# A change to a kernel

A Trainium2 kernel in Tile. Each change is traced through the code before it is run; then its result is given, and at the end why.

## The inputs

From the reference program:

~~~python
D_MODEL = 1024
BATCH = 1
SEQ = 2048
DEPTH = 2
D_MIX = D_MODEL
GLA_HEADS = 4
GLA_DK = 64
GLA_DV = 128
GLA_WIDTH = GLA_HEADS * GLA_DV
GLA_KEY_WIDTH = GLA_HEADS * GLA_DK
GLA_GATE_RANK = 16
GLA_GATE_TEMP = 16.0
GLA_CHUNK = 64
MLA_HEADS = 4
MLA_NOPE = 128
MLA_ROPE = 64
MLA_QK = MLA_NOPE + MLA_ROPE
MLA_DV = 128
MLA_WIDTH = MLA_HEADS * MLA_DV
MLA_Q_RANK = 256
MLA_KV_RANK = 128
ROPE_THETA = 10000.0
Q_BLOCK = 128
EPS = 1e-6
IN_SPLITS = (GLA_KEY_WIDTH, GLA_KEY_WIDTH, GLA_WIDTH, GLA_GATE_RANK, GLA_WIDTH,
             MLA_Q_RANK, MLA_KV_RANK, MLA_ROPE, MLA_WIDTH)
D_IN = sum(IN_SPLITS)
kernel_name = "hymba_gla_mla_hybrid_trunk"
_drawn_inputs = setup_inputs
def setup_inputs(seed: int = 0) -> dict:
    key = jax.random.key(seed)
    ks = jax.random.split(key, 16)
    f32 = jnp.float32
    def w(k, shape, fan_in):
        return jax.random.normal(k, shape, f32) * (fan_in ** -0.5)
    def gain(k, shape):
        return 1.0 + 0.02 * jax.random.normal(k, shape, f32)
    x = jax.random.normal(ks[0], (BATCH, SEQ, D_MODEL), f32)
    offsets = jax.random.randint(ks[1], (BATCH, 1), 0, 1024, dtype=jnp.int32)
    positions = offsets + jnp.arange(SEQ, dtype=jnp.int32)[None, :]
    return {
        "x": x,
        "positions": positions,
        "norm_g": gain(ks[2], (DEPTH, D_MODEL)),
        "w_in": w(ks[3], (DEPTH, D_MODEL, D_IN), D_MODEL),
        "w_gla_gate_up": w(ks[4], (DEPTH, GLA_GATE_RANK, GLA_KEY_WIDTH), GLA_GATE_RANK),
        "b_gla_gate": 0.01 * jax.random.normal(ks[5], (DEPTH, GLA_KEY_WIDTH), f32),
        "gla_norm_g": gain(ks[6], (DEPTH, GLA_DV)),
        "mla_q_norm_g": gain(ks[7], (DEPTH, MLA_Q_RANK)),
        "w_uq": w(ks[8], (DEPTH, MLA_Q_RANK, MLA_HEADS * MLA_QK), MLA_Q_RANK),
        "mla_kv_norm_g": gain(ks[9], (DEPTH, MLA_KV_RANK)),
        "w_ukv": w(ks[10], (DEPTH, MLA_KV_RANK, MLA_HEADS * (MLA_NOPE + MLA_DV)), MLA_KV_RANK),
        "q_head_g": gain(ks[11], (DEPTH, MLA_QK)),
        "k_head_g": gain(ks[12], (DEPTH, MLA_QK)),
        "w_out": w(ks[13], (DEPTH, D_MIX, D_MODEL), D_MIX),
    }
def setup_inputs(seed=0):
    import zlib
    import numpy as np
    out = dict(_drawn_inputs(seed))
    spreads = {}
    factors = {'b_gla_gate': 8.0,
     'gla_norm_g': 4.583,
     'mla_q_norm_g': 8.0,
     'mla_kv_norm_g': 8.0,
     'q_head_g': 8.0,
     'k_head_g': 8.0}
    for name, (base, spread) in spreads.items():
        noise = np.random.default_rng([zlib.crc32(name.encode()), seed]).standard_normal(out[name].shape)
        drawn = base * np.exp(spread * noise) if base else spread * noise
        out[name] = __import__('jax').numpy.asarray(drawn.astype(out[name].dtype))
    for name, factor in factors.items():
        out[name] = (out[name] * factor).astype(out[name].dtype)
    return out
~~~

## The kernel

This version passes the check below. Parts that the changes do not touch are left out, as marked.

~~~python
import math
from contextlib import ExitStack
import numpy as np
import concourse.bass as bass
import concourse.tile as tile
from concourse import mybir
from concourse._compat import with_exitstack
F32 = mybir.dt.float32
F32R = mybir.dt.float32r
I32 = mybir.dt.int32
AF = mybir.ActivationFunctionType
ALU = mybir.AluOpType
AX = mybir.AxisListType
PSUM = bass.MemoryType.PSUM
DRAM = bass.MemoryType.DRAM
P = 128
S = 2048
D = 1024
NT = S // P
KT = D // P
DEPTH = 2
HEADS = 4
EPS = 1e-6
# ... lines 24 to 26 left out
QD = 512
NQD = S // QD
NTP = 3
NQ = 4
NSTG = 3
NYC = 10
QPOS = [(0, 3), (1, 1), (1, 3), (2, 1), (2, 3), (3, 0)] + [(p, b) for p in range(3, 7) for b in (1, 3)] + [(7, 0), (7, 1)]
PRE = (2, 4, 5, 6)
PACE = [(-1.0, 0.151, 5.4, 2.1, 2, 10),
        (-0.6, 0.162, 1.8, 6.2, 3, 8)]
PEO = {mybir.EngineType.PE}
BOOT = {mybir.EngineType.PE, mybir.EngineType.Activation, mybir.EngineType.DVE}
# ... lines 39 to 46 stand in the diff
        nc.sync.dma_start(out=o, in_=i)
    cp = ctx.enter_context(tc.tile_pool(name="cp", bufs=1))
    lp = ctx.enter_context(tc.tile_pool(name="lp", bufs=2))
    up = ctx.enter_context(tc.tile_pool(name="up", bufs=NUNITS))
    hp = ctx.enter_context(tc.tile_pool(name="hp", bufs=2))
    dp = ctx.enter_context(tc.tile_pool(name="dp", bufs=1, space=DRAM))
    cst = cp.tile([P, C_KEPT], F32, name="cst")
    ident = cst[:, C_ID:C_ID + P]
    mask = cst[:, C_MASK:C_MASK + P]
    gmask = cst[:, C_GM:C_GM + P]
    tri_r = cp.tile([P, P], F32R, name="tri_r")
    ind = cst[:, C_IND:C_IND + 2]
    ones = cp.tile([P, 2], F32, name="ones")
# ... lines 60 to 65 left out
    x0 = xT.rearrange("(k p) s -> p k s", p=P)
    xd = [dp.tile([P, 4, KT, P], F32, name=f"xd{q}") for q in range(NQD)]
    sd = [dp.tile([P, QD], F32, name=f"sd{q}") for q in range(NQD)]
    gd = [dp.tile([P, 512], F32, name=f"gd{t}") for t in range(NT)]
    yd = [dp.tile([P, KT, QD], F32, name=f"yd{q}") for q in range(NQD)]
    qd = [dp.tile([P, HEADS, 2, 192], F32, name=f"qd{g}") for g in range(NG)]
    def unit(shape, dt, name):
        return up.tile(shape, dt, tag="u", name=name)
    def tr(o, i):
        k = i.shape[0]
        T.transpose(o, i, ident[:k, :k])
    def mm3(o, lh, ll, rh, rl, start, stop):
        T.matmul(o, lhsT=lh, rhs=rh, start=start, stop=False)
        T.matmul(o, lhsT=lh, rhs=rl, start=False, stop=False)
        T.matmul(o, lhsT=ll, rhs=rh, start=False, stop=stop)
    def rsq(pool, v, n, y, tag, bufs=2):
        l = pool.tile([P, n], F32, tag=tag + "l", name="rl", bufs=bufs)
        A.activation(out=l, in_=v, func=AF.Ln)
        y0 = pool.tile([P, n], F32, tag=tag + "y", name="ry", bufs=bufs)
        A.activation(out=y0, in_=l, func=AF.Exp, scale=-0.5)
        q = pool.tile([P, n], F32, tag=tag + "q", name="rq", bufs=bufs)
        V.tensor_tensor(out=q, in0=y0, in1=y0, op=ALU.mult)
        V.tensor_tensor(out=q, in0=q, in1=v, op=ALU.mult)
        V.tensor_scalar(out=q, in0=q, scalar1=-0.5, scalar2=1.5, op0=ALU.mult, op1=ALU.add)
        V.tensor_tensor(out=y, in0=y0, in1=q, op=ALU.mult)
    def addeps(v):
        V.tensor_scalar(out=v, in0=v, scalar1=EPS, scalar2=None, op0=ALU.add)
    def logsig(pool, z, n, tag, bufs=2, a=None):
        if a is None:
            a = pool.tile([P, n], F32, tag=tag, name="ls_a", bufs=bufs)
        A.activation(out=a, in_=z, func=AF.Abs)
        A.activation(out=a, in_=a, func=AF.Exp, scale=-1.0)
        A.activation(out=a, in_=a, func=AF.Ln, bias=1.0)
        V.scalar_tensor_tensor(out=a, in0=z, scalar=0.0, in1=a, op0=ALU.min, op1=ALU.subtract)
        return a
    def silu(pool, z, tag, a=None, r=None, m=None):
        if r is None:
            a = logsig(pool, z, 512, tag, a=a)
            A.activation(out=a, in_=a, func=AF.Exp)
# ... lines 105 to 117 stand in the diff
    tc.keep_in_program_order(A.preload_act_table_set("natural_log_exp_and_others"))
    pos_i = sin.rearrange("p t c -> p (t c)")[0:NT, 0:P].bitcast(I32)
    pos_f = cos.rearrange("p t c -> p (t c)")[0:NT, 0:P]
    def rotary(pool, ps):
        tr(ps[:, 0:NT], pos_f)
        pos = pool.tile([P, NT], F32, name="pos", bufs=1)
        V.tensor_copy(pos, ps[:, 0:NT])
        ang = pool.tile([P, NT, 32], F32, tag="osn", name="ang")
        V.tensor_tensor(out=ang, in0=pos.unsqueeze(2).broadcast_to([P, NT, 32]),
                        in1=cst[:, C_IF:C_IF + 32].unsqueeze(1).broadcast_to([P, NT, 32]), op=ALU.mult)
        kk = pool.tile([P, NT, 32], F32, tag="osn", name="kk")
        magic = 1.5 * 2.0 ** 23
        V.tensor_scalar(out=kk, in0=ang, scalar1=float(np.float32(1.0 / (2 * math.pi))), scalar2=magic,
                        op0=ALU.mult, op1=ALU.add)
        V.tensor_scalar(out=kk, in0=kk, scalar1=-magic, scalar2=None, op0=ALU.add)
        rest = 2 * math.pi
        for i in range(5):
# ... lines 135 to 137 left out
            else:
                c = float(np.float32(rest))
            V.scalar_tensor_tensor(out=ang, in0=kk, scalar=-c, in1=ang, op0=ALU.mult, op1=ALU.add)
            rest -= c
        lim = 3.1415925
        V.tensor_scalar(out=ang, in0=ang, scalar1=lim, scalar2=-lim, op0=ALU.min, op1=ALU.max)
        V.tensor_scalar(out=kk, in0=ang, scalar1=-1.0, scalar2=None, op0=ALU.mult)
        V.tensor_tensor(out=kk, in0=ang, in1=kk, op=ALU.max)
        V.tensor_scalar(out=kk, in0=kk, scalar1=-1.0, scalar2=math.pi / 2, op0=ALU.mult, op1=ALU.add)
        A.activation(out=cos, in_=kk, func=AF.Sin)
        tc.keep_in_program_order(A.activation(out=sin, in_=ang, func=AF.Sin))
        tc.keep_in_program_order(A.preload_act_table_set("natural_log_exp_and_others"))
        V.tensor_scalar(out=nsin, in0=sin, scalar1=-1.0, scalar2=None, op0=ALU.mult)
    def rope(eng, pool, o, i, n, c, s, ns, tag, u=None):
        if u is None:
            u = pool.tile([P, n, 64], F32, tag=tag, name="ropeu", bufs=1)
        c2 = c.unsqueeze(2).broadcast_to([P, n, 2, 32])
        eng.tensor_tensor(out=u.rearrange("p n (a b) -> p n a b", a=2),
                          in0=i.rearrange("p n (a b) -> p n a b", a=2), in1=c2, op=ALU.mult)
        w = pool.tile([P, n, 64], F32, tag=tag + "w", name="ropew", bufs=1)
        eng.tensor_tensor(out=w[:, :, 0:32], in0=i[:, :, 32:64], in1=ns, op=ALU.mult)
# ... lines 159 to 190 stand in the diff
            tc.keep_in_program_order(A.activation(out=w, in_=w3, func=AF.Copy))
            tc.keep_in_program_order(V.tensor_tensor(out=w[64:96, :], in0=w3[64:96, :], in1=w[64:96, :].bitcast(F32),
                                                     op=ALU.subtract))
        r["finish_w3"] = finish_w3
        def finish():
            sc = 192.0 ** -0.5
            tc.keep_in_program_order(V.tensor_tensor(out=r["gqk"], in0=qk2[:, 0:1], in1=qk2[:, 1:2], op=ALU.mult))
            tc.keep_in_program_order(V.tensor_scalar(out=r["gqk"], in0=r["gqk"], scalar1=sc, scalar2=None, op0=ALU.mult))
            tc.keep_in_program_order(V.tensor_scalar(out=r["gqr"], in0=r["gqr"], scalar1=sc, scalar2=None, op0=ALU.mult))
        r["finish"] = finish
    def wchunk(stage, kk, src, cols, n, name, scale, lo=None, us=None, halves=(0, 1)):
        us, pieces = wpieces(stage, kk, src, cols, n, name, scale, lo, us, halves)
        for load, split in pieces:
            load()
            split()
        return us
    def wpieces(stage, kk, src, cols, n, name, scale, lo=None, us=None, halves=(0, 1)):
# ... lines 208 to 211 left out
        def load(half, k0):
            if k0 == 0:
                for part in "hl":
                    us[part, half] = unit([P, 4, n], F32R, f"{name}_{part}{half}")
            st = sts[half, k0] = stage(half, k0)
            r0 = half * 512 + k0 * P
            if laid:
                dma(st, src[:, half * 4 + k0:half * 4 + k0 + kk, :])
                return
            for c, c_src, w in cols:
                dma(st[:, :, c:c + w], src[r0:r0 + kk * P, c_src:c_src + w].rearrange("(k p) c -> p k c", p=P))
        def split(half, k0):
            st = sts.pop((half, k0))
            hi, ll = us["h", half][:, k0:k0 + kk, :], us["l", half][:, k0:k0 + kk, :]
            if scale[0] == "rows":
                for k in range(kk):
                    g = scale[1][:, half * 4 + k0 + k:half * 4 + k0 + k + 1]
                    if lo is G and k % 2 == 1:
                        G.tensor_scalar(out=st[:, k, :], in0=st[:, k, :], scalar1=g, scalar2=None, op0=ALU.mult)
                        A.activation(out=hi[:, k, :], in_=st[:, k, :], func=AF.Copy)
                        G.tensor_tensor(out=ll[:, k, :], in0=st[:, k, :], in1=hi[:, k, :].bitcast(F32),
                                        op=ALU.subtract)
                        continue
                    A.activation(out=hi[:, k, :], in_=st[:, k, :], func=AF.Copy, scale=g)
                    V.scalar_tensor_tensor(out=ll[:, k, :], in0=st[:, k, :], scalar=g,
                                           in1=hi[:, k, :].bitcast(F32), op0=ALU.mult, op1=ALU.subtract)
            elif half == 0 and lo is V:
                A.activation(out=hi, in_=st, func=AF.Copy, scale=scale[1])
                V.scalar_tensor_tensor(out=ll, in0=st, scalar=scale[1], in1=hi.bitcast(F32),
                                       op0=ALU.mult, op1=ALU.subtract)
            else:
                if half == 0:
                    A.activation(out=st, in_=st, func=AF.Copy, scale=scale[1])
                A.activation(out=hi, in_=st, func=AF.Copy)
                lo.tensor_tensor(out=ll, in0=st, in1=hi.bitcast(F32), op=ALU.subtract)
        keys = [(half, k0) for half in halves for k0 in range(0, 4, kk)]
        return us, [(lambda i=i: load(*i), lambda i=i: split(*i)) for i in keys]
    def split_small(stage, src, n, g, hi, lo):
        sv = stage()[:, 0:n]
        dma(sv, src)
        A.activation(out=hi, in_=sv, func=AF.Copy, scale=g)
        V.scalar_tensor_tensor(out=lo, in0=sv, scalar=g, in1=hi.bitcast(F32), op0=ALU.mult, op1=ALU.subtract)
    def wk(us, k, n):
        return us["h", k // 4][:, k % 4, 0:n], us["l", k // 4][:, k % 4, 0:n]
    smalls = [{} for _ in range(DEPTH)]
    wi, wo = {}, {}
    COLS = {"mi": (w_mi, 464), "qk": (w_qk, 512), "v": (w_v, 512), "gt": (w_gt, 512), "mg": (w_mg, 512)}
    def pool_stage(pool, kk, tag="stg", bufs=3):
        return lambda n: (lambda half, k0: pool.tile([P, kk, 512], F32, tag=tag, name="stg", bufs=bufs)[:, :, 0:n])
    def wi_pieces(l, which, stage, kk=2, lo=None):
        src, n = COLS[which]
        wi[which], pieces = wpieces(stage, kk, src[l], None, n, f"w{which}{l}", ("rows", smalls[l]["g8"]),
                                    lo)
        return pieces
    def load_wi(l, which, wp):
        for load, split in wi_pieces(l, which, pool_stage(wp, 2)(COLS[which][1])):
            load()
# ... lines 269 to 276 left out
    def block(o, hT, us, n, ins=None):
        for k in range(KT):
            wh, wl = wk(us, k, n)
            mm3(o[:, 0:n], hT[:, 0, k, :], hT[:, 1, k, :], wh, wl, k == 0, k == KT - 1)
            for f in (ins or {}).get(k, ()):
                f()
    def open_work(st, l):
        wp = st.enter_context(tc.tile_pool(name=f"wp{l}", bufs=2, reuse_waits="tile"))
        pp = st.enter_context(tc.tile_pool(name=f"pp{l}", bufs=1, space=PSUM, reuse_waits="tile"))
        return wp, pp
    def acc(pp, name):
        return pp.tile([P, 512], F32, tag="acc", name=name, bufs=4)
    def gps(pp, shape, name):
        return pp.tile(shape, F32, tag="g", name=name, bufs=3)
    def x_tile(wp, name):
        return wp.tile([P, D], F32, tag="x", name=name, bufs=3)
    def hT_tile(name):
        return hp.tile([P, 2, KT, P], F32R, tag="hT", name=name)
    def x_src(l, t):
        return xt[t] if l == 0 else xd[t // 4][:, t % 4]
    def split_x(xs, hT, half, lo=None):
        ks = slice(half * 4, half * 4 + 4)
# ... lines 299 to 311 stand in the diff
    def pass1(l, wp, pp, w1, lat, hT01):
        sm = smalls[l]
        lr = w1.tile([P, 2, 3, 32], F32R, name="lr", bufs=1)
        Z = w1.tile([P, 2, 256], F32, name="Z", bufs=1)
        V.memset(lr.bitcast(F32), 0.0)
        V.memset(lr[:, :, 0:3:2, 16:17].bitcast(F32), 1.0)
        V.memset(Z, 0.0)
        lrTs, las, gts, lns, ops, qks, vps, glas = ({} for _ in range(8))
        xs, sss, hTs = {}, {}, dict(hT01)
        def prep_x(t):
            xs[t] = x_tile(wp, "xt")
            for ks in ((slice(0, 512), slice(512, 1024)) if l == 0 and t == 0 else (slice(0, D),)):
                dma(xs[t][:, ks], x_src(l, t).rearrange("p k c -> p (k c)")[:, ks])
        def prep_h(t, half):
# ... lines 326 to 345 stand in the diff
            V.tensor_scalar(out=lt[:, 0:3:2, 0:16], in0=mi[:, 448:464].unsqueeze(1).broadcast_to([P, 2, 16]),
                            scalar1=r, scalar2=None, op0=ALU.mult)
            V.scalar_tensor_tensor(out=lt[:, 1, 0:16], in0=mi[:, 448:464], scalar=r, in1=lt[:, 0, 0:16].bitcast(F32),
                                   op0=ALU.mult, op1=ALU.subtract)
            v = v3[:, t, :]
            jk = w1.tile([P, 256], F32, tag="jk", name="jk", bufs=1)
            A.activation(out=jk, in_=mi[:, 0:256], func=AF.Square, scale=1.0 / 16.0, accum_out=v[:, 0:1])
            A.activation(out=jk[:, 0:128], in_=mi[:, 256:384], func=AF.Square, scale=128.0 ** -0.5,
                         accum_out=v[:, 1:2])
            A.activation(out=jk[:, 128:192], in_=mi[:, 384:448], func=AF.Square, scale=192.0 ** -0.5,
                         accum_out=v[:, 2:3])
            V.tensor_scalar(out=v, in0=v, scalar1=rt[:, t, 2:3], scalar2=EPS, op0=ALU.mult, op1=ALU.add)
            r2 = w1.tile([P, 2], F32, name="r2")
            rsq(w1, v[:, 0:2], 2, r2, "lr2")
            V.tensor_scalar(out=r2, in0=r2, scalar1=r, scalar2=None, op0=ALU.mult)
            ln = w1.tile([P, 512], F32, tag="vs", name="ln")
            V.tensor_scalar(out=ln[:, 0:256], in0=mi[:, 0:256], scalar1=r2[:, 0:1], scalar2=None, op0=ALU.mult)
            V.tensor_scalar(out=ln[:, 256:384], in0=mi[:, 256:384], scalar1=r2[:, 1:2], scalar2=None, op0=ALU.mult)
            V.scalar_tensor_tensor(out=kpe[:, t, :], in0=mi[:, 384:448], scalar=r, in1=sm["gkr"],
                                   op0=ALU.mult, op1=ALU.mult)
            lns[t] = ln
        def lat_t(t):
            ps = gps(pp, [P, 4, P], "tp")
            ln = lns.pop(t)
# ... lines 370 to 372 left out
        def gates_a(t):
            ps = gps(pp, [P, 4, P], "tp")
            tr(ps[0:96, 0, :], lr[:, t % 2].rearrange("p a b -> p (a b)").bitcast(F32))
            lrT = w1.tile([96, P], F32R, name="lrT", bufs=1)
            A.activation(out=lrT, in_=ps[0:96, 0, :], func=AF.Copy)
            lrTs[t] = lrT
        def gates_b(t):
            lg = gps(pp, [P, 512], "lg")
            T.matmul(lg[:, 0:256], lhsT=lrTs.pop(t), rhs=sm["w3"], start=True, stop=True)
            la = logsig(w1, lg[:, 0:256], 256, "la", 1)
            lah = w1.tile([P, 2, 256], F32R, name="lah", bufs=1)
            A.activation(out=lah[:, 0, :], in_=la, func=AF.Copy)
            V.tensor_tensor(out=lah[:, 1, :], in0=la, in1=lah[:, 0, :].bitcast(F32), op=ALU.subtract)
            las[t] = la, lah
        def gates_c(t):
            la, lah = las.pop(t)
            bp = gps(pp, [P, 512], "bp")
            for i in range(2):
                T.matmul(bp[:, 0:256], lhsT=tri_r, rhs=lah[:, i, :], start=(i == 0), stop=(i == 1))
            for p in range(2):
                T.matmul(bp[:, 256 + 2 * p:258 + 2 * p], lhsT=la[:, p * P:(p + 1) * P], rhs=ind,
                         start=True, stop=True)
            ep = w1.tile([P, 256], F32, name="ep", bufs=1)
            en = w1.tile([P, 256], F32, name="en", bufs=1)
            es = w1.tile([P, 2, 2], F32, name="es", bufs=3)
            A.activation(out=ep, in_=bp[:, 0:256], func=AF.Exp)
            A.activation(out=en, in_=bp[:, 0:256], func=AF.Exp, scale=-1.0)
            A.activation(out=es, in_=bp[:, 256:260].rearrange("p (a b) -> p a b", a=2), func=AF.Exp)
            gts[t] = ep, en, es
        e2p = [None]
        def gla_b(t, qk):
            ep, en, es = gts.pop(t)
            qkp = w1.tile([P, 512], F32, name="qkp", bufs=1)
# ... lines 406 to 410 left out
            if t > 0:
                dd = w1.tile([P, 2], F32, name="dd")
                V.tensor_tensor(out=dd, in0=es[:, :, 0], in1=e2p[0], op=ALU.mult)
                Tt = w1.tile([P, 2, 256], F32, name="Tt", bufs=1)
# ... lines 415 to 417 left out
                Tr = wp.tile([P, 2, 2, 256], F32R, tag="x", name="Tr", bufs=3)
                A.activation(out=Tr[:, 0], in_=Tt, func=AF.Copy)
                V.tensor_tensor(out=Tr[:, 1], in0=Tt, in1=Tr[:, 0].bitcast(F32), op=ALU.subtract)
            kq = wp.tile([P, 4, 256], F32R, tag="stg", name="kq", bufs=3)
            A.activation(out=kq[:, 0, :], in_=qkp[:, 256:512], func=AF.Copy)
            V.tensor_tensor(out=kq[:, 1, :], in0=qkp[:, 256:512], in1=kq[:, 0, :].bitcast(F32), op=ALU.subtract)
            e2p[0] = es[:, :, 1]
            glas[t] = {"qkp": qkp, "Tt": Tt, "Tr": Tr, "kq": kq}
        def gla_qT(t):
            qkp, kq = glas[t]["qkp"], glas[t]["kq"]
            ps = gps(pp, [P, 4, P], "tp")
# ... lines 429 to 432 left out
            if t > 0:
                qv, qT = kq[:, 2:4, :], qkT[:, 0:2, :].rearrange("p a b -> p (a b)")
                A.activation(out=qv[:, 0, :], in_=qT, func=AF.Copy)
                V.tensor_tensor(out=qv[:, 1, :], in0=qT, in1=qv[:, 0, :].bitcast(F32), op=ALU.subtract)
            glas[t]["qkT"] = qkT
        def gla_at(t):
            qkT = glas[t]["qkT"]
            am = w1.tile([P, 4, P], F32, name="am", bufs=1)
            ats = [gps(pp, [P, 2, P], "at") for _ in range(2)]
            for p in range(2):
                for r in range(2):
                    rows = slice(r * 64, r * 64 + 64)
                    T.matmul(ats[r][:, p, :], lhsT=qkT[rows, 2 + p, :], rhs=qkT[rows, p, :],
                             start=True, stop=True)
            for r in range(2):
                V.tensor_tensor(out=am[:, r:4:2, :], in0=ats[r],
                                in1=gmask.unsqueeze(1).broadcast_to([P, 2, P]), op=ALU.mult)
            glas[t]["am"] = am
        def gla_v(t, vp):
            vs = w1.tile([P, 512], F32, tag="vs", name="vs")
            A.activation(out=vs, in_=vp, func=AF.Copy, scale=rt[:, t, 0:1])
            vr = wp.tile([P, 2, 512], F32R, tag="stg", name="vr", bufs=3)
            A.activation(out=vr[:, 0, :], in_=vp, func=AF.Copy, scale=rt[:, t, 0:1])
            V.tensor_tensor(out=vr[:, 1, :], in0=vs, in1=vr[:, 0, :].bitcast(F32), op=ALU.subtract)
            glas[t]["vs"], glas[t]["vr"] = vs, vr
        def gla_kv(t):
            Tt, kq, vr = glas[t]["Tt"], glas[t]["kq"], glas[t]["vr"]
            kv = gps(pp, [P, 2, 256], "kv")
# ... lines 461 to 463 left out
            for rows, cols in ((slice(0, 64), slice(0, 128)), (slice(64, 128), slice(128, 256))):
                if t == 0:
                    V.tensor_copy(Z[rows, :, cols], kv[rows, :, cols])
                else:
                    V.tensor_tensor(out=Z[rows, :, cols], in0=kv[rows, :, cols], in1=Tt[rows, :, cols],
                                    op=ALU.add)
        def gla_o(t):
            gl = glas.pop(t)
            Tr, kq, am, vs = gl["Tr"], gl["kq"], gl["am"], gl["vs"]
            op = acc(pp, "op")
            if t > 0:
                for p in range(2):
                    qs, o = slice(p * P, (p + 1) * P), op[:, p * 256:(p + 1) * 256]
                    for i, (a, b) in enumerate(((0, 0), (0, 1), (1, 0))):
                        T.matmul(o, lhsT=kq[:, 2 + a, qs], rhs=Tr[:, b, p, :], start=(p == 0 and i == 0), stop=False,
                                 skip_group_check=True)
            for h in range(HEADS):
                T.matmul(op[:, h * P:(h + 1) * P], lhsT=am[:, h, :], rhs=vs[:, h * P:(h + 1) * P],
                         start=(t == 0 and h == 0), stop=(h == HEADS - 1), skip_group_check=True)
            v4 = w1.tile([P, 4], F32, name="v4")
            jk = w1.tile([P, 256], F32, tag="jk", name="jk", bufs=1)
            for h in range(HEADS):
                A.activation(out=jk[:, 0:128], in_=op[:, h * P:(h + 1) * P], func=AF.Square,
                             scale=128.0 ** -0.5, accum_out=v4[:, h:h + 1])
            addeps(v4)
            r4 = w1.tile([P, 4], F32, name="r4")
            rsq(w1, v4, 4, r4, "r4")
            osn = w1.tile([P, 512], F32, tag="osn", name="osn")
# ... lines 492 to 494 left out
            dma(od[t], osn)
        def tail(t):
            return {2: [lambda: gla_kv(t)], 4: [lambda: gla_o(t)]}
        def go(f, *a):
            return lambda: f(*a)
        def merge(*ds):
            r = {}
            for d in ds:
                for k, v in d.items():
                    r.setdefault(k, []).extend(v)
            return r
        boot = {}
        tri = None
        def pair(p):
            a, b = 2 * p, 2 * p + 1
            more = b + 1 < NT
            bt = [{k[1]: v for k, v in boot.items() if k[0] == i and p == 0} for i in range(4)]
# ... lines 512 to 518 stand in the diff
                if l == 0:
                    A.activation(out=tri_r, in_=tri, func=AF.Copy)
# ... lines 521 to 527 stand in the diff
            if p == 2 and l == 0:
                rotary(w1, gps(pp, [P, 512], "pps"))
            wl = {}
            if not more:
                for which, blks in (("gt", (2, 3)), ("mg", (4, 5))):
                    pc = wi_pieces(l, which, pool_stage(wp, 2)(512))
                    for i, (load, split) in enumerate(pc):
                        wl.setdefault(blks[i // 2], {})[2 + 4 * (i % 2)] = [load, split]
# ... lines 536 to 542 stand in the diff
                  merge({0: [go(gates_b, b)], 1: [go(lat_t, b)], 3: [go(gla_qT, a)], 6: [go(gla_at, a), go(gates_c, b)]}, bt[3],
                        wl.get(3, {})))
# ... lines 545 to 578 stand in the diff
                pm[2][1]()
# ... lines 580 to 590 stand in the diff
                pv = wi_pieces(l, "v", pool_stage(wp, 2)(512))
                pv[0][0]()
                pv[1][0]()
                boot.update({(1, 1): [pv[0][1], pv[2][0]], (1, 3): [pv[1][1], pv[3][0]], (1, 5): [pv[2][1]],
                             (2, 1): [pv[3][1]]})
            pair(0)
            sm["finish"]()
        for p in range(1, NT // 2):
            pair(p)
        gt = acc(pp, "gt")
        block(gt, pass2.hT[0], wi["gt"], 512, merge(tail(NT - 1), {0: [go(pass2.prep, l, wp, 1)]}))
        return gt
    class pass2:
        hT = {}
        @staticmethod
        def prep(l, wp, t):
            hf = x_tile(wp, "hf2")
            dma(hf, x_src(l, t).rearrange("p k c -> p (k c)"))
            hT = hT_tile("hT2")
            hv = hf.rearrange("p (k c) -> p k c", k=KT)
            A.activation(out=hT[:, 0], in_=hv, func=AF.Copy)
            V.tensor_tensor(out=hT[:, 1], in0=hv, in1=hT[:, 0].bitcast(F32), op=ALU.subtract)
            pass2.hT[t] = hT
        @staticmethod
        def run(l, wp, pp, w2, gt0, lat):
            sm = smalls[l]
            go = lambda f, *a: (lambda: f(*a))
# ... lines 618 to 623 left out
            stage = lambda name: wp.tile([P, 2, 512], F32, tag="stg", name=name, bufs=3)
            gens = Gens(l, w2, lambda name: acc(pp, name).rearrange("p (a b) -> p a b", a=2),
                        lambda: gps(pp, [P, 2, 256], "tp"), alloc_q,
                        lambda: stage("stg")[:, 0, :], 1, lat)
            for b in range(NT // 4):
                ts_ = slice(4 * b, 4 * b + 4)
                rope(G, w2, kpe[:, ts_, :], kpe[:, ts_, :], 4, cos[:, ts_, :], sin[:, ts_, :], nsin[:, ts_, :],
                     "qr")
            uq = w2.tile([P, 2, 2, 768], F32R, name="uq", bufs=1)
            for k in range(2):
                for c in range(2):
                    cs = slice(c * 384, c * 384 + 384)
                    split_small(gens.ast, w_uq[l, k * P:(k + 1) * P, cs], 384, sm["mqg"][:, k:k + 1],
                                uq[:, 0, k, cs], uq[:, 1, k, cs])
            qlats = {}
            def qlat(t):
# ... lines 640 to 642 left out
                G.tensor_copy(lh, lat[:, 0:2, tok])
                G.tensor_tensor(out=ll, in0=lat[:, 0:2, tok], in1=lh.bitcast(F32), op=ALU.subtract)
                qlats[t] = lh, ll
            def queries(t):
                lh, ll = qlats.pop(t)
# ... lines 648 to 652 left out
                for c in range(2):
                    qp = (acc(pp, "qp") if c else pp.tile([P, 512], F32, tag="tp", name="qp"))[:, 0:384]
# ... lines 655 to 658 left out
                for h, qp in enumerate(qps):
                    A.activation(out=qs[:, h, :], in_=qp, func=AF.Square, scale=192.0 ** -0.5, accum_out=v4[:, h:h + 1])
                addeps(v4)
                rsq(w2, v4, HEADS, r4, "rq")
                for h, qp in enumerate(qps):
# ... lines 664 to 666 left out
                    else:
                        A.activation(out=qs[:, h, 0:128], in_=qp[:, 0:128], func=AF.Copy, scale=r4[:, h:h + 1])
# ... lines 669 to 684 left out
                ps = gps(pp, [P, 4, P], "tp")
# ... lines 686 to 711 left out
            for p in range(NT // 2):
                a, b = 2 * p, 2 * p + 1
                more = b + 1 < NT
# ... lines 715 to 734 left out
    class Gens:
# ... lines 736 to 762 left out
        def kv(self, h, g):
# ... lines 764 to 773 left out
            for i in range(2):
                A.activation(out=st[:, i, 256:384], in_=kvp[:, i, 0:128], func=AF.Square, scale=192.0 ** -0.5,
                             accum_out=v2[:, i:i + 1])
# ... lines 777 to 820 left out
    def phase_b(l, pre, lat):
        sm = smalls[l]
        goff, gratio, slead, slast, vlead, ypos = PACE[l]
        with tc.tile_pool(name=f"bp{l}", bufs=2, reuse_waits="tile") as bpl, \
                tc.tile_pool(name=f"bps{l}", bufs=1, space=PSUM, reuse_waits="tile") as bps:
# ... lines 826 to 829 left out
                        lambda: bps.tile([P, 2, 256], F32, tag="tp", name="tp", bufs=NTP), alloc_q,
                        lambda: bpl.tile([P, 512], F32, tag="stg", name="stg", bufs=NSTG), 2, lat)
# ... lines 832 to 896 left out
                    ps = bps.tile([P, 2, 256], F32, tag="tp", name="tp", bufs=NTP)
# ... lines 898 to 935 left out
                        ps = bps.tile([P, 2, 256], F32, tag="tp", name="tp", bufs=NTP)
# ... lines 937 to 985 left out
                wo[c] = wchunk(lambda hf, k0: bpl.tile([P, 512], F32, tag="stg", name="stg", bufs=NSTG).unsqueeze(1),
                               1, w_out[l], [(0, c * 512, 512)], 512, f"wo{c}_{l}", ("gla", sm["glag"]), lo,
                               us=wo.get(c), halves=(half,))
# ... lines 989 to 1026 left out
                    st = bpl.tile([P, 512], F32, tag="stg", name="stg", bufs=NSTG)
# ... lines 1028 to 1037 left out
    def phase_c(l, wc, pp, yu):
        more = l + 1 < DEPTH
# ... lines 1040 to 1042 left out
        ys, sts, xs, ac = {}, {}, {}, {}
        for k in range(4):
            ys[0, k] = yu[k // 2][:, k % 2]
        xn, hT01 = {}, {}
        def prep_x(t):
            xn[t] = wc.tile([P, D], F32, tag="x", name="xt", bufs=2)
            dma(xn[t], x_src(l + 1, t).rearrange("p k c -> p (k c)"))
        def prep_h(t, half):
# ... lines 1051 to 1054 left out
            st = sts[q, k // 2] = wc.tile([P, 2, 512], F32, tag="stg", name="yst", bufs=3)
# ... lines 1056 to 1067 left out
        def part(ps, q, m, ks, ins=None):
            c, cs = m // 4, slice((m % 4) * P, (m % 4 + 1) * P)
            for k in ks:
                wh, wl = wk(wo[c], k, 512)
# ... lines 1072 to 1075 left out
        def done(ps, q, m):
# ... lines 1077 to 1086 left out
            sq = wc.tile([P, QD], F32, tag="sq", name="sq", bufs=1)
            A.activation(out=sq, in_=xc, func=AF.Square)
            G.tensor_tensor(out=ac[q], in0=ac[q], in1=sq, op=ALU.add)
            if m == KT - 1:
                dma(sd[q], ac.pop(q))
        go = lambda f, *a: (lambda: f(*a))
# ... lines 1093 to 1099 left out
        for q in range(NQD):
            if q == 1 and more:
                wm = wi_pieces(l + 1, "mi", lambda half, k0: wc.tile([P, 2, 512], F32, tag="stg", name="stg",
# ... lines 1103 to 1105 left out
            if q == 0:
                for m in range(3):
                    head[m] = acc(pp, "co")
                    part(head[m], q, m, range(4))
            for m in range(KT):
                ins = {}
                if m + 3 < KT:
                    ins.setdefault(0, []).append(go(xload, q, m + 3))
                elif not last:
                    ins.setdefault(0, []).append(go(xload, q + 1, m + 3 - KT))
                if wm:
                    ld, sp = wm.pop(0)
                    ins.setdefault(1, []).append(ld)
                    ins.setdefault(5, []).append(sp)
                if not last and m in (4, 5, 6):
                    ins.setdefault(2, []).append(go(yload, q + 1, 2 * (m - 4)))
                if not last and m == KT - 1:
                    ins.setdefault(0, []).append(go(ysplit, q + 1, 0))
                    ins.setdefault(1, []).append(go(ysplit, q + 1, 1, G))
                    for k in range(2, KT):
                        ins.setdefault(k, []).append(go(ysplit, q + 1, k, G if k % 3 == 1 else V))
                    ins.setdefault(2, []).insert(0, go(yload, q + 1, 6))
                if last and more:
                    if m == 4:
                        ins.setdefault(0, []).append(lambda: load_wi(l + 1, "qk", wc))
                    for t in range(2):
                        if m == 3 + t:
                            ins.setdefault(3, []).append(go(prep_x, t))
                        if m == 5 + t:
                            ins.setdefault(2, []).append(go(prep_h, t, 0))
                            ins.setdefault(3, []).append(go(prep_h, t, 1))
                if m in head:
                    part(head[m], q, m, range(4, KT), ins)
                    for k in range(4):
                        for f in ins.get(k, ()):
                            f()
                else:
                    ps = head[m] = acc(pp, "co")
                    part(ps, q, m, range(KT), ins)
                done(head.pop(m), q, m)
        return hT01
    hT01 = {}
    for l in range(DEPTH + 1):
        if l > 0:
            with tc.tile_pool(name=f"wc{l}", bufs=2, reuse_waits="tile") as wc, \
                    tc.tile_pool(name=f"pc{l}", bufs=1, space=PSUM, reuse_waits="tile") as pc, \
                    tc.manual_schedule(engines=PEO):
                hT01 = phase_c(l - 1, wc, pc, yu)
        if l == DEPTH:
            break
        with tc.tile_pool(name=f"lt{l}", bufs=1, reuse_waits="tile") as ltp:
            lat = ltp.tile([P, 3, S], F32, name="lat")
            with ExitStack() as st:
                wp, pp = open_work(st, l)
                with tc.manual_schedule(engines=PEO):
                    with tc.tile_pool(name=f"w1{l}", bufs=2, reuse_waits="tile") as w1:
                        gt = pass1(l, wp, pp, w1, lat, hT01)
# ... lines 1163 to 1170 stand in the diff
    c[:, C_ID:C_ID + P] = np.eye(P)
    c[:, C_MASK:C_MASK + P] = np.where(i[None, :] <= i[:, None], 0.0, -1e30)
    c[:, C_GM:C_GM + P] = (i[:, None] <= i[None, :])
    s, t = i[:, None], i[None, :]
    tri = np.where((t < 64) & (s > t) & (s < 64), -1.0, 0.0) + np.where((t >= 64) & (s >= 64) & (s <= t), 1.0, 0.0)
    c[:, C_TRI:C_TRI + P] = tri / 16.0
    c[:64, C_IND] = 1.0 / 16.0
    c[64:, C_IND + 1] = 1.0 / 16.0
    e = -np.arange(0, 64, 2, dtype=np.float32) / np.float32(64)
    c[:, C_IF:C_IF + 32] = np.power(np.float32(10000.0), e, dtype=np.float32)[None, :]
    return c
def _laid(inputs):
    a = dict(inputs)
    a["xT"] = inputs["x"][0].T
    a["xt"] = np.asarray(inputs["x"][0]).reshape(NT, P, KT, P).transpose(0, 3, 2, 1)
    w = np.asarray(inputs["w_in"])
    groups = {"w_mi": np.r_[1552:2000, 1024:1040], "w_qk": np.r_[0:512], "w_v": np.r_[512:1024],
# ... lines 1188 to 1193 stand in the diff
    from concourse.bass_utils import run_bass_kernel_spmd
    nc = bacc.Bacc("TRN2", target_bir_lowering=False, num_devices=1)
    arrays, args = {}, []
    laid = _laid(inputs)
    for name in _INS:
        a = np.ascontiguousarray(laid[name])
        arrays[f"in_{name}"] = a
        args.append(nc.dram_tensor(f"in_{name}", a.shape, mybir.dt.from_np(a.dtype), kind="ExternalInput").ap())
    arrays["in_consts"] = _consts()
    args.append(nc.dram_tensor("in_consts", (P, C_TOT), F32, kind="ExternalInput").ap())
    args.append(nc.dram_tensor("out", (D, S), F32, kind="ExternalOutput").ap())
    with tile.TileContext(nc, schedule_with_timeline_sim=True) as tc:
        trunk(tc, *args)
    r = run_bass_kernel_spmd(nc, [arrays], core_ids=[0])
    return np.ascontiguousarray(r.results[0]["out"].T)[None]
~~~

## The check

Each version is built for the chip and then run in the instruction-level simulator with its race detector on. The run must end, and the outputs must be finite and agree with the reference within bounds. A version can fail by a data race, a semaphore race, a deadlock, NaN or inf, wrong values, a read of memory that it has not written, or a refusal by the build. The simulator fills memory that was never written with NaN and refuses most reads of bytes that still belong to an earlier tile. Tile gives a tile its slot at its first write; tiles of one tag take their slots in the order in which the code first writes them, while other ready work may be reordered; a deadlock over slots is found when the kernel is built.

## Change 1, to the kernel above

~~~diff
--- before.py
+++ after.py
@@ -39,8 +39,8 @@
 C_ID, C_MASK, C_GM, C_IND, C_IF, C_TRI = 0, 128, 256, 384, 386, 418
 C_KEPT, C_TOT = 418, 546
 @with_exitstack
-def trunk(ctx: ExitStack, tc: tile.TileContext, xT, xt, positions, norm_g, w_mi, w_qk, w_v, w_gt, w_mg, w_up, b_up, gla_g,
-          mq_g, w_uq, mkv_g, w_ukv, q_g, k_g, w_out, consts, out):
+def trunk(ctx: ExitStack, tc: tile.TileContext, x, xT, xt, positions, w_mi, w_qk, w_v, w_gt, w_mg, pk, w3s,
+          w_uq, w_ukv, w_out, consts, out):
     nc = tc.nc
     V, A, T, G = nc.vector, nc.scalar, nc.tensor, nc.gpsimd
     def dma(o, i):
@@ -105,13 +105,10 @@
             V.tensor_tensor(out=a, in0=z, in1=a, op=ALU.mult)
             return a
         a = pool.tile([P, 512], F32, tag=tag, name="ls_a")
-        A.activation(out=a, in_=z, func=AF.Abs, scale=r)
-        A.activation(out=a, in_=a, func=AF.Exp, scale=-1.0)
-        A.activation(out=a, in_=a, func=AF.Ln, bias=1.0)
-        V.tensor_scalar(out=m, in0=z, scalar1=0.0, scalar2=r, op0=ALU.min, op1=ALU.mult)
-        G.tensor_tensor(out=a, in0=m, in1=a, op=ALU.subtract)
+        V.tensor_scalar(out=m, in0=z, scalar1=r, scalar2=None, op0=ALU.mult)
+        logsig(pool, m, 512, tag, a=a)
         A.activation(out=a, in_=a, func=AF.Exp)
-        V.scalar_tensor_tensor(out=a, in0=z, scalar=r, in1=a, op0=ALU.mult, op1=ALU.mult)
+        V.tensor_tensor(out=a, in0=m, in1=a, op=ALU.mult)
         return a
     od = [dp.tile([P, 512], F32, name=f"od{t}") for t in range(NT)]
     G.memset(ones, 1.0)
@@ -159,32 +156,17 @@
         eng.tensor_tensor(out=w[:, :, 32:64], in0=i[:, :, 0:32], in1=s, op=ALU.mult)
         eng.tensor_tensor(out=o, in0=u, in1=w, op=ALU.add)
     def layer_g8(l):
-        g8 = lp.tile([P, KT], F32, name="g8")
-        dma(g8, norm_g[l].rearrange("(k p) -> p k", p=P))
-        smalls[l]["g8"] = g8
+        r = smalls[l]
+        r["pk"] = lp.tile([P, 142], F32, name="pk")
+        dma(r["pk"][:, 0:14], pk[l, :, 0:14])
+        r["g8"], r["glag"], r["mqg"], r["mkvg"] = (r["pk"][:, a:b] for a, b in ((0, 8), (8, 9), (9, 11), (11, 12)))
     def layer_small(l):
-        def sdma(o, i):
-            (nc.gpsimd if l == 0 else nc.sync).dma_start(out=o, in_=i)
         r = smalls[l]
-        r["glag"] = lp.tile([P, 1], F32, name="glag")
-        sdma(r["glag"], gla_g[l].rearrange("(k p) -> p k", p=P))
-        r["mqg"] = lp.tile([P, 2], F32, name="mqg")
-        sdma(r["mqg"], mq_g[l].rearrange("(k p) -> p k", p=P))
-        r["mkvg"] = lp.tile([P, 1], F32, name="mkvg")
-        sdma(r["mkvg"], mkv_g[l].rearrange("(k p) -> p k", p=P))
-        qk2 = lp.tile([P, 2], F32, name="qk2")
-        sdma(qk2[:, 0:1], q_g[l, 0:P].rearrange("(k p) -> p k", p=P))
-        sdma(qk2[:, 1:2], k_g[l, 0:P].rearrange("(k p) -> p k", p=P))
+        dma(r["pk"][:, 14:142], pk[l, :, 14:142])
+        qk2, r["gqr"], r["gkr"] = (r["pk"][:, a:b] for a, b in ((12, 14), (14, 78), (78, 142)))
         r["gqk"] = lp.tile([P, 1], F32, name="gqk")
-        r["gqr"] = lp.tile([P, 64], F32, name="gqr")
-        sdma(r["gqr"], q_g[l, P:192].partition_broadcast(P))
-        r["gkr"] = lp.tile([P, 64], F32, name="gkr")
-        sdma(r["gkr"], k_g[l, P:192].partition_broadcast(P))
         w3 = lp.tile([96, 256], F32, name="w3", bufs=1)
-        V.memset(w3, 0.0)
-        for i in range(3):
-            sdma(w3[32 * i:32 * i + 16, :], w_up[l])
-            sdma(w3[32 * i + 16:32 * i + 17, :], b_up[l].unsqueeze(0))
+        dma(w3, w3s[l])
         r["w3"] = lp.tile([96, 256], F32R, name="w3r", bufs=1)
         def finish_w3():
             w = r["w3"]
@@ -299,13 +281,10 @@
         xv = xs.rearrange("p (k c) -> p k c", k=KT)[:, ks, :]
         A.activation(out=hT[:, 0, ks, :], in_=xv, func=AF.Copy)
         (lo or V).tensor_tensor(out=hT[:, 1, ks, :], in0=xv, in1=hT[:, 0, ks, :].bitcast(F32), op=ALU.subtract)
-    def norm(pool, ps, ss, t, n):
-        for i in range(n):
-            T.matmul(ps[:, 2 * i:2 * i + 2], lhsT=ss[:, i * P:(i + 1) * P], rhs=ones, start=True, stop=True)
-        v = pool.tile([P, n], F32, tag=f"xv{n}", name="xv")
-        V.tensor_scalar(out=v, in0=ps[:, 0:2 * n:2], scalar1=1.0 / D, scalar2=EPS, op0=ALU.mult, op1=ALU.add)
-        r = pool.tile([P, n], F32, tag=f"xs{n}", name="xs")
-        rsq(pool, v, n, r, f"xr{n}")
+    def norm(pool, v, t, n):
+        addeps(v)
+        r = pool.tile([P, n], F32, tag=f"xs{n}", name="xs", bufs=1)
+        rsq(pool, v, n, r, f"xr{n}", 1)
         V.tensor_copy(rt[:, t:t + n, 0], r)
         V.tensor_scalar(out=rt[:, t:t + n, 1], in0=r, scalar1=0.125, scalar2=None, op0=ALU.mult)
         V.tensor_tensor(out=rt[:, t:t + n, 2], in0=r, in1=r, op=ALU.mult)
@@ -326,20 +305,26 @@
             if half == 0:
                 hTs[t] = hT_tile("hT")
             split_x(xs[t], hTs[t], half)
-        def prep_s(t):
-            sq = wp.tile([P, D], F32, tag="stg", name="sq", bufs=3)
-            G.tensor_tensor(out=sq, in0=xs[t], in1=xs[t], op=ALU.mult)
-            for n in (512, 256):
-                G.tensor_tensor(out=sq[:, 0:n], in0=sq[:, 0:n], in1=sq[:, n:2 * n], op=ALU.add)
-            sss[t] = w1.tile([P, P], F32, tag="ss", name="ss")
-            G.tensor_tensor(out=sss[t], in0=sq[:, 0:P], in1=sq[:, P:2 * P], op=ALU.add)
-        def prep_n(t):
-            norm(w1, pp.tile([P, 8], F32, tag="tp", name="tp"), sss.pop(t), t, 1)
+        def norm_load(t):
+            sss[t] = w1.tile([P, D], F32, tag="xn", name="xn", bufs=1)
+            dma(sss[t], x[t * P:(t + 1) * P, :])
+        def norm_s(t):
+            if t % 2 == 0:
+                sss["v"] = w1.tile([P, 2], F32, tag="xv", name="xv")
+            xn, v = sss.pop(t), sss["v"]
+            A.activation(out=xn, in_=xn, func=AF.Square, scale=1.0 / 32.0, accum_out=v[:, t % 2:t % 2 + 1])
+            if t % 2:
+                norm(w1, v, t - 1, 2)
         def load_s(q):
             sss[q] = w1.tile([P, QD], F32, tag="ss", name="ss", bufs=1)
             dma(sss[q], sd[q])
         def norm_q(q):
-            norm(w1, pp.tile([P, 8], F32, tag="tp", name="tp"), sss.pop(q), 4 * q, 4)
+            ps, ss = pp.tile([P, 8], F32, tag="tp", name="tp"), sss.pop(q)
+            for i in range(4):
+                T.matmul(ps[:, 2 * i:2 * i + 2], lhsT=ss[:, i * P:(i + 1) * P], rhs=ones, start=True, stop=True)
+            v = w1.tile([P, 4], F32, tag="xv", name="xv")
+            V.tensor_scalar(out=v, in0=ps[:, 0:8:2], scalar1=1.0 / D, scalar2=None, op0=ALU.mult)
+            norm(w1, v, 4 * q, 4)
         def lat_chain(t, mi):
             lt = lr[:, t % 2]
             r = rt[:, t, 0:1]
@@ -512,7 +497,7 @@
             mi = acc(pp, "mi")
             block(mi, hTs[a], wi["mi"], 464,
                   merge(bt[0], tail(a - 1) if p else {}, {0: [go(prep_h, b, 0)], 2: [go(prep_h, b, 1)]} if p else {},
-                        {7: [go(prep_n, a)]} if l == 0 else {4: [go(norm_q, p // 2)]} if p % 2 == 0 else {}))
+                        {2: [go(norm_q, 0)]} if l > 0 and p == 0 else {}))
             lat_chain(a, mi)
             if p == 0:
                 sm["finish_w3"]()
@@ -521,7 +506,7 @@
             mi = acc(pp, "mi")
             if l > 0 and p % 2 == 1 and more:
                 load_s(p // 2 + 1)
-            block(mi, hTs[b], wi["mi"], 464, merge({6: [go(prep_n, b)]} if l == 0 else {}, {3 if p else 5: [go(gates_a, a)], 5 if p else 7: [go(gates_b, a)]}, bt[1]))
+            block(mi, hTs[b], wi["mi"], 464, merge({3 if p else 5: [go(gates_a, a)], 5 if p else 7: [go(gates_b, a)]}, bt[1]))
             lat_chain(b, mi)
             if p == 1 and l == 0:
                 tc.keep_in_program_order(V.tensor_copy(pos_f, pos_i))
@@ -536,7 +521,7 @@
             qk = acc(pp, "qk")
             block(qk, hTs[a], wi["qk"], 512,
                   merge({1: [go(lat_t, a)], 4: [go(gates_c, a)], 5: [go(gates_a, b)]}, bt[2], wl.get(2, {}),
-                        {0: [go(prep_x, b + 1)]} if more else {}))
+                        {0: [go(prep_x, b + 1)], 2: [go(norm_load, b + 1)] if l == 0 else []} if more else {}))
             gla_b(a, qk)
             vp = acc(pp, "vp")
             block(vp, hTs[a], wi["v"], 512,
@@ -545,34 +530,39 @@
             gla_v(a, vp)
             qk = acc(pp, "qk")
             block(qk, hTs[b], wi["qk"], 512,
-                  merge(tail(a), {0: [go(prep_x, b + 2)] + ([go(prep_s, b + 1)] if l == 0 else []), 6: [go(prep_h, b + 1, 0)]} if more
+                  merge(tail(a), {0: [go(prep_x, b + 2)], 3: [go(norm_s, b + 1), go(norm_load, b + 2)] if l == 0 else [], 6: [go(prep_h, b + 1, 0)]} if more
                         else {0: [go(pass2.prep, l, wp, 0)]}, wl.get(4, {})))
             gla_b(b, qk)
             vp = acc(pp, "vp")
             block(vp, hTs[b], wi["v"], 512,
                   merge({3: [go(gla_qT, b)], 6: [go(gla_at, b)]},
-                        {0: [go(prep_h, b + 1, 1)] + ([go(prep_s, b + 2)] if l == 0 else [])} if more else {}, wl.get(5, {})))
+                        {0: [go(prep_h, b + 1, 1)], 4: [go(norm_s, b + 2)] if l == 0 else [go(norm_q, p // 2 + 1)] if p % 2 else []} if more else {}, wl.get(5, {})))
             gla_v(b, vp)
         with tc.manual_schedule(engines=BOOT):
             if l == 0:
-                prep_x(0)
+                xs[0] = x_tile(wp, "xt")
+                xh = lambda i: dma(xs[0][:, i * 512:(i + 1) * 512],
+                                   xt[0].rearrange("p k c -> p (k c)")[:, i * 512:(i + 1) * 512])
+                xh(0)
                 layer_g8(0)
                 pm = wi_pieces(0, "mi", boot_stage("mi"))
                 pq = wi_pieces(0, "qk", boot_stage("qk"))
                 pv = wi_pieces(0, "v", pool_stage(wp, 2)(512))
-                for load, _ in pm:
+                pm[0][0]()
+                xh(1)
+                for load, _ in pm[1:]:
                     load()
                 prep_x(1)
+                dma(cst[:, 0:C_MASK], consts[:, 0:C_MASK])
+                layer_small(0)
+                norm_load(0)
                 for load, _ in pq:
                     load()
-                dma(cst[:, 0:C_MASK], consts[:, 0:C_MASK])
-                layer_small(0)
-                dma(pos_i, positions.rearrange("a (t p) -> (a t) p", p=P))
                 dma(cst[:, C_MASK:C_KEPT], consts[:, C_MASK:C_KEPT])
                 tri = w1.tile([P, P], F32, tag="ss1", name="tri", bufs=1)
                 dma(tri, consts[:, C_TRI:C_TOT])
+                dma(pos_i, positions.rearrange("a (t p) -> (a t) p", p=P))
                 prep_h(0, 0)
-                prep_s(0)
                 pm[0][1]()
                 prep_h(0, 1)
                 pm[1][1]()
@@ -580,11 +570,12 @@
                 pm[3][1]()
                 prep_h(1, 0)
                 prep_h(1, 1)
-                prep_s(1)
+                norm_s(0)
+                norm_load(1)
+                norm_s(1)
                 pv[0][0]()
-                pv[1][0]()
                 boot.update({(0, 4): [pq[0][1]], (0, 6): [pq[1][1]], (1, 2): [pq[2][1]],
-                             (1, 5): [pq[3][1], pv[2][0]], (2, 1): [pv[0][1], pv[3][0]], (2, 4): [pv[1][1]],
+                             (1, 5): [pq[3][1], pv[1][0]], (2, 1): [pv[0][1], pv[2][0], pv[3][0]], (2, 4): [pv[1][1]],
                              (2, 7): [pv[2][1]], (3, 2): [pv[3][1]]})
             else:
                 load_s(0)
@@ -1163,8 +1154,7 @@
                     with tc.tile_pool(name=f"w2{l}", bufs=2, reuse_waits="tile") as w2:
                         pre = pass2.run(l, wp, pp, w2, gt, lat)
             yu = phase_b(l, pre, lat)
-_INS = ["xT", "xt", "positions", "norm_g", "w_mi", "w_qk", "w_v", "w_gt", "w_mg", "w_gla_gate_up", "b_gla_gate", "gla_norm_g", "mla_q_norm_g", "w_uq",
-        "mla_kv_norm_g", "w_ukv", "q_head_g", "k_head_g", "w_out"]
+_INS = ["x", "xT", "xt", "positions", "w_mi", "w_qk", "w_v", "w_gt", "w_mg", "smalls", "w3s", "w_uq", "w_ukv", "w_out"]
 def _consts():
     c = np.zeros((P, C_TOT), np.float32)
     i = np.arange(P)
@@ -1188,6 +1178,17 @@
               "w_gt": np.r_[1040:1552], "w_mg": np.r_[2000:2512]}
     for name, c in groups.items():
         a[name] = w[:, :, c].reshape(DEPTH, KT, P, len(c)).transpose(0, 2, 1, 3)
+    by = lambda n, k: np.asarray(inputs[n]).reshape(DEPTH, -1, P)[:, 0:k].transpose(0, 2, 1)
+    qg, kg = (np.asarray(inputs[n]) for n in ("q_head_g", "k_head_g"))
+    every = lambda v: np.broadcast_to(v[:, None, :], (DEPTH, P, v.shape[1]))
+    a["smalls"] = np.concatenate([by("norm_g", 8), by("gla_norm_g", 1), by("mla_q_norm_g", 2), by("mla_kv_norm_g", 1),
+                                  qg[:, 0:P, None], kg[:, 0:P, None], every(qg[:, P:]), every(kg[:, P:])], axis=2)
+    w3 = np.zeros((DEPTH, 96, 256), np.float32)
+    for i in range(3):
+        w3[:, 32 * i:32 * i + 16] = inputs["w_gla_gate_up"]
+        w3[:, 32 * i + 16] = inputs["b_gla_gate"]
+    a["w3s"] = w3
+    a["x"] = np.asarray(inputs["x"])[0]
     return a
 def kernel(**inputs):
     import concourse.bacc as bacc
~~~

### Trace

1. The diff, hunk by hunk.
   - `trunk` signature and `_INS`: `x`, `pk`, `w3s` enter; seven small inputs leave.
   - `silu` with `r`: `m` becomes `z*r`, `logsig` runs on `m`, and the last product reads `m`.
   - `layer_g8`/`layer_small`: one `pk` tile [P,142] in `lp`, loaded by two DMAs; `w3` loaded whole, with its memset removed.
   - `norm`: takes `v` ready as mean squares; `xs{n}` and the `rsq` tags get 1 buffer.
   - `prep_s`/`prep_n` are replaced by `norm_load`/`norm_s` (tags `xn`, 1 buffer, and `xv`); `norm_q` keeps its matmul and PSUM tag `tp`.
   - `pair`: inserts move between blocks.
   - Boot: DMA order, `xh`, and `pv` loads rescheduled.
   - `_laid`: builds `smalls`, `w3s`, `x`.

2. Arguments. `_INS` has 14 names, then consts and out, making 16. `trunk` takes `x, xT, xt, positions, w_mi, w_qk, w_v, w_gt, w_mg, pk, w3s, w_uq, w_ukv, w_out, consts, out`: 16, in the same order, with "smalls" landing on `pk`. `dict(inputs)` already holds "x" as (1,2048,1024), but `a["x"] = np.asarray(inputs["x"])[0]` replaces it, so `x[t * P:(t + 1) * P, :]` is [128,1024].

3. Packed columns. `by("norm_g", 8)` takes (2,1024) to (2,8,128), then (2,128,8): element [p,k] is norm_g[k*128+p], the old rearrangement. The widths 8+1+2+1+1+1+64+64 make 142. The kernel reads g8 0:8, glag 8:9, mqg 9:11, mkvg 11:12, qk2 12:14, gqr 14:78, gkr 78:142, which agree. `qg[:, P:]` is 64 wide, since MLA_QK is 192. The first DMA fills 0:14, including qk2; the second fills 14:142. Every column has a writer.

4. Does `finish` damage a neighbour? It scales `r["gqr"]` in place, columns 14:78 only, and `gkr` is a disjoint slice. `lp` has 2 buffers, so layer 1's `pk` does not displace layer 0's `glag`, still read in phase b. For layer 1, the calls of `layer_g8` and `layer_small` stand in left-out lines, so their order cannot be checked; for layer 0 the boot has `layer_g8(0)` first.

5. `w3` without the memset: are rows 17-31 unwritten? `w3s` is `np.zeros((DEPTH, 96, 256))` with rows 32i..32i+16 filled, and `dma(w3, w3s[l])` writes all 96 rows before `finish_w3` reads them. No NaN source remains.

6. `silu`. m = r*z. `logsig` then forms |m|, exp(-|m|), ln(1+.), min(m,0)-a, which is log sigmoid(m); Exp gives sigmoid, and a*m is silu. The old form computed the same with r inside (r is positive). Operands: Vector reads `z` as its one possible PSUM tensor; `m` was already read by GpSimd, so it lies in SBUF. `m` now lives until the last product; `logsig` makes no tile of its own, since it receives `a=a`. No new slot wait arises within `silu`.

7. `norm_s` arithmetic. Square with scale 1/32 and `accum_out` gives sum(x²)/1024, the mean. `addeps` adds EPS once; `norm_q` now scales with `scalar2=None` and gets EPS from `norm`, also once. The accumulator column is `t % 2`; `norm(w1, v, t - 1, 2)` runs on odd t, writing `rt[:, t-1:t+1]`. Both columns are written by then.

8. Coverage of `rt` in layer 0. Boot: `norm_s(0)`, `norm_load(1)`, `norm_s(1)` fill rows 0,1 before `pair(0)`. Pair 0 (b=1): `norm_load(2)` in qk of a, `norm_s(2)` and `norm_load(3)` in qk of b at k=3, `norm_s(3)` in v of b at k=4, giving rows 2,3 before pair 1's `lat_chain(2)`. Pair 3 (b=7) gives rows 8,9. Pair 6 (b=13) loads 14 and 15; pair 7 has `more` false. The rows end at 15.

9. `xn` with one buffer: could it lock? `norm_load(1)`'s DMA waits for the in-place Square of `norm_s(0)`, whose data come from `norm_load(0)`, emitted earlier. In `3: [go(norm_s, b + 1), go(norm_load, b + 2)]` the reader likewise precedes the next writer. No operand of `norm_s` comes from PE. `xv` with two buffers takes a new tile per pair, and the old one's last reader is in `norm`.

10. Layer 1. Pair 0 runs `norm_q(0)` in the mi block, before `lat_chain(0)`, after `load_s(0)`. Pair 1 loads q=1 before mi of b and runs `norm_q(1)` in v of b, filling rows 4-7 before pair 2. Pairs 3 and 5 serve q=2 and 3; pair 7 does neither. `ss` has one buffer: each load follows the earlier matmuls. PSUM: acc 4 + g 3 + tp 1 = 8 banks, unchanged. The four [P,2] matmuls with start share one bank, and by the Trainium skill's PSUM page `first_mm` clears bits and not data, so the earlier columns remain readable.

11. `stg` slots in layer 0 pass 1, three buffers (what `boot_stage` uses is left out). `pv[0]` takes one in boot, `pv[1]` at (1,5), `pv[2]` at (2,1). `pv[3]` needs the slot of `pv[0]`, whose split precedes it in that same list. `kq(0)` takes `pv[1]`'s, split at (2,4) before `gla_b(a)`; `vr(0)` takes `pv[2]`'s, split at (2,7); `kq(1)` takes `pv[3]`'s, split at (3,2). `vr(1)` takes that of `kq(0)`, last read by `gla_o(0)` in the tail inside qk of b. No cycle, and the `sq` tiles that competed are gone. The v block's k=6,7 come after the split at (3,2).

12. Boot loads. `xh(0)` and `xh(1)` cover columns 0:512 and 512:1024 before `prep_h(0, 0)` and `prep_h(0, 1)`. `pos_i`, `tri` and the constants keep writers ahead of their readers. The Activation queue is fixed in boot: `norm_s(1)` precedes `pq[0][1]`, while its DMA is emitted after the pq loads. If those loads needed slots freed by pq splits, the order on SP would matter; SP is not in BOOT, and the `boot_stage` lines are left out.

13. Space. Unpadded, `pk` is 568*2 = 1136 bytes; the removed 64+8+16+8+16+512+512 also make 1136. `w1` in layer 0 gains 4096 for `xn` and loses 1024 for `ss`: about 3 KiB. The total cannot be formed, as NUNITS is unseen.

14. Weighing. No printed line yields a fault. The riskiest new access is the single `xn` slot refilled by `norm_load(1)`, closed by `norm_s(0)` emitted before it and dependent on nothing later. What remains is 3 KiB of space and unseen layer 1 calls. The forecast is a pass.

Verdict before the run: it passes the check (chance of passing: 84 in 100).

### Result

The version passed the check. It also gave the right result on a Trainium2 chip.

## Why change 1 passed

A near version deadlocked:

~~~text
DeadlockException: Deadlock detected!
Tile kq_443 (needed by I-444, InstActivation from kernel.py::406) is waiting for a slot of tag 'stg' of pool 'wp0' (bufs=3); all of that tag's slots are held by stg_397, xn_371, xn_372.
If the tiles on a line above must be live at the same time, raise bufs= for their tag or give some of them another tag.
  line 1205, in kernel: with tile.TileContext(nc, schedule_with_timeline_sim=True) as tc:
~~~

From that version to this one:

~~~diff
--- before.py
+++ after.py
@@ -306,13 +306,14 @@
                 hTs[t] = hT_tile("hT")
             split_x(xs[t], hTs[t], half)
-        def norm_load(p):
-            sss[p] = [wp.tile([P, D], F32, tag="stg", name="xn", bufs=3) for _ in range(2)]
-            for i in range(2):
-                dma(sss[p][i], x[(2 * p + i) * P:(2 * p + i + 1) * P, :])
-        def norm_p(p):
-            v = w1.tile([P, 2], F32, tag="xv", name="xv")
-            for i, xn in enumerate(sss.pop(p)):
-                A.activation(out=xn, in_=xn, func=AF.Square, scale=1.0 / 32.0, accum_out=v[:, i:i + 1])
-            norm(w1, v, 2 * p, 2)
+        def norm_load(t):
+            sss[t] = w1.tile([P, D], F32, tag="xn", name="xn", bufs=1)
+            dma(sss[t], x[t * P:(t + 1) * P, :])
+        def norm_s(t):
+            if t % 2 == 0:
+                sss["v"] = w1.tile([P, 2], F32, tag="xv", name="xv")
+            xn, v = sss.pop(t), sss["v"]
+            A.activation(out=xn, in_=xn, func=AF.Square, scale=1.0 / 32.0, accum_out=v[:, t % 2:t % 2 + 1])
+            if t % 2:
+                norm(w1, v, t - 1, 2)
         def load_s(q):
             sss[q] = w1.tile([P, QD], F32, tag="ss", name="ss", bufs=1)
@@ -518,10 +519,8 @@
                     for i, (load, split) in enumerate(pc):
                         wl.setdefault(blks[i // 2], {})[2 + 4 * (i % 2)] = [load, split]
-            if l == 0 and more:
-                norm_load(p + 1)
             qk = acc(pp, "qk")
             block(qk, hTs[a], wi["qk"], 512,
                   merge({1: [go(lat_t, a)], 4: [go(gates_c, a)], 5: [go(gates_a, b)]}, bt[2], wl.get(2, {}),
-                        {0: [go(prep_x, b + 1)]} if more else {}))
+                        {0: [go(prep_x, b + 1)], 2: [go(norm_load, b + 1)] if l == 0 else []} if more else {}))
             gla_b(a, qk)
             vp = acc(pp, "vp")
@@ -532,5 +531,5 @@
             qk = acc(pp, "qk")
             block(qk, hTs[b], wi["qk"], 512,
-                  merge(tail(a), {0: [go(prep_x, b + 2)], 6: [go(prep_h, b + 1, 0)]} if more
+                  merge(tail(a), {0: [go(prep_x, b + 2)], 3: [go(norm_s, b + 1), go(norm_load, b + 2)] if l == 0 else [], 6: [go(prep_h, b + 1, 0)]} if more
                         else {0: [go(pass2.prep, l, wp, 0)]}, wl.get(4, {})))
             gla_b(b, qk)
@@ -538,5 +537,5 @@
             block(vp, hTs[b], wi["v"], 512,
                   merge({3: [go(gla_qT, b)], 6: [go(gla_at, b)]},
-                        {0: [go(prep_h, b + 1, 1)], 4: [go(norm_p, p + 1)] if l == 0 else [go(norm_q, p // 2 + 1)] if p % 2 else []} if more else {}, wl.get(5, {})))
+                        {0: [go(prep_h, b + 1, 1)], 4: [go(norm_s, b + 2)] if l == 0 else [go(norm_q, p // 2 + 1)] if p % 2 else []} if more else {}, wl.get(5, {})))
             gla_v(b, vp)
         with tc.manual_schedule(engines=BOOT):
@@ -572,5 +571,7 @@
                 prep_h(1, 0)
                 prep_h(1, 1)
-                norm_p(0)
+                norm_s(0)
+                norm_load(1)
+                norm_s(1)
                 pv[0][0]()
                 boot.update({(0, 4): [pq[0][1]], (0, 6): [pq[1][1]], (1, 2): [pq[2][1]],
~~~

The place most likely to break was the slot supply of tag `stg` in `wp0`, three buffers shared by the weight stages, `kq` and `vr`. This version keeps the norm input out of it: `sss[t] = w1.tile([P, D], F32, tag="xn", name="xn", bufs=1)` gives it a tag of its own.

The near version drew both tiles of a pair from `stg` (`for _ in range(2)`) and called `norm_load(p + 1)` before the qk block of `a`. Their reader `norm_p(p + 1)` stood in the v block of `b`, after `gla_b(a, qk)`, whose `kq` needs a `stg` slot. The message names the holders: `stg_397, xn_371, xn_372`. Two slots were thus held across `kq`'s first write, and `stg_397`, likely one of the staged `v` pieces, held the third. `pair(0)` is built under `tc.manual_schedule(engines=BOOT)`, and `BOOT` lists Activation, so there the Squares of `norm_p(1)` could not move ahead of `kq`'s copy on that engine.

With its own single slot, `xn` can wait only for its own reader, and each refill follows it: `norm_s(0)` before `norm_load(1)`, and `3: [go(norm_s, b + 1), go(norm_load, b + 2)]`. `norm_s` itself uses only Activation and Vector work on loaded data. The deciding rule, that a tile waits for a slot of its tag until a holder is released, comes from the message.

The trace in hindsight. The forecast was right. Step 11 decided it, with step 9: four `pv` stages, `kq` and `vr` fit three slots because splits at (2,1), (2,4), (2,7) and (3,2) precede each need, and `xn` has its own slot.

Step 1 miscounts: eight inputs leave, not seven (`norm_g`, `w_up`, `b_up`, `gla_g`, `mq_g`, `mkv_g`, `q_g`, `k_g`). Step 11 is false in one detail: `gla_o(0)` does not read `kq(0)`, since its reads of `kq` stand under `if t > 0:`. The reader of `kq(0)` in that tail can only be `gla_kv(0)`, which comes earlier in the same block, so the slot is free in time for `vr(1)` and the conclusion stands.

Steps 4, 12 and 13 rested on left-out lines: layer 1's calls, `boot_stage`, `NUNITS`. The pass settles those doubts for the check: order, boot slots and the roughly 3 KiB of growth all held.

To carry over. When a change adds a staging tile to a Tile pool, check whether it shares a tag with tiles first written between its load and its last reader; a tag of its own, with each refill after the reader, removes that cycle.
